# A change to a kernel

A Trainium2 kernel in raw Bass for eight cores. Each change is traced through the code before it is run; then its result is given, and at the end why.

## The inputs

From the reference program:

~~~python
D_MODEL = 2048
BATCH = 8
SEQ = 2048
DEPTH = 1
MEM_LEN = 256
NORM_EPS = 1e-6
MIX_WIDTH = D_MODEL
POOL_WIDTH = MIX_WIDTH // 2
POOL_WINDOWS = (2, 4, 8, 16)
POOL_GROUP = POOL_WIDTH // len(POOL_WINDOWS)
RWKV_WIDTH = MIX_WIDTH - POOL_WIDTH
RWKV_HEAD = 64
RWKV_HEADS = RWKV_WIDTH // RWKV_HEAD
GN_EPS = 64e-5
DECAY_LORA = max(32, int(round(1.8 * RWKV_WIDTH ** 0.5 / 32)) * 32)
AAA_LORA = max(32, int(round(1.8 * RWKV_WIDTH ** 0.5 / 32)) * 32)
GATE_LORA = max(32, int(round(0.6 * RWKV_WIDTH ** 0.8 / 32)) * 32)
SHIFT_COLS = 3 * RWKV_WIDTH + DECAY_LORA + AAA_LORA + GATE_LORA
IN_COLS = POOL_WIDTH + SHIFT_COLS
XATTN_HEADS = 4
XATTN_HEAD_DIM = D_MODEL // XATTN_HEADS
MOE_GROUPS = 4
MOE_EXPERTS_PER_GROUP = 4
MOE_EXPERTS = MOE_GROUPS * MOE_EXPERTS_PER_GROUP
MOE_TOPK = 2
MOE_FF = D_MODEL // 4
kernel_name = "hybrid_pool_rwkv7_memxattn_hmoe"
def setup_inputs(seed: int = 0) -> dict:
    key = jax.random.key(seed)
    ks = iter(jax.random.split(key, 40))
    f32 = jnp.float32
    L, D, C = DEPTH, D_MODEL, RWKV_WIDTH
    def nrm(shape, scale):
        return jax.random.normal(next(ks), shape, f32) * scale
    def gain(shape, base=1.0):
        return base + 0.02 * jax.random.normal(next(ks), shape, f32)
    def unif(shape, lo, hi):
        return jax.random.uniform(next(ks), shape, f32, lo, hi)
    return {
        'x': nrm((BATCH, SEQ, D), 1.0),
        'mem': nrm((BATCH, MEM_LEN, D), 1.0),
        'norm_mix_g': gain((L, D)),
        'w_in': nrm((L, D, IN_COLS), D ** -0.5),
        'pool_w': nrm((L, len(POOL_WINDOWS), POOL_GROUP, POOL_GROUP), POOL_GROUP ** -0.5),
        'pool_scale': gain((L, POOL_WIDTH)),
        'rwkv_mu': unif((L, SHIFT_COLS), 0.0, 1.0),
        'rwkv_w0': unif((L, C), -6.5, -1.5),
        'rwkv_w2': nrm((L, DECAY_LORA, C), 0.5 * DECAY_LORA ** -0.5),
        'rwkv_a0': nrm((L, C), 0.1),
        'rwkv_a2': nrm((L, AAA_LORA, C), AAA_LORA ** -0.5),
        'rwkv_g2': nrm((L, GATE_LORA, C), GATE_LORA ** -0.5),
        'rwkv_k_k': gain((L, C), 0.85),
        'rwkv_k_a': gain((L, C)),
        'rwkv_r_k': nrm((L, RWKV_HEADS, RWKV_HEAD), 0.1),
        'rwkv_ln_w': gain((L, C)),
        'rwkv_ln_b': nrm((L, C), 0.02),
        'w_out': nrm((L, MIX_WIDTH, D), MIX_WIDTH ** -0.5),
        'norm_xattn_g': gain((L, D)),
        'norm_mem_g': gain((L, D)),
        'xattn_w_q': nrm((L, D, D), D ** -0.5),
        'xattn_w_kv': nrm((L, D, 2 * D), D ** -0.5),
        'xattn_w_o': nrm((L, D, D), D ** -0.5),
        'norm_ffn_g': gain((L, D)),
        'moe_w_group': nrm((L, D, MOE_GROUPS), D ** -0.5),
        'moe_b_group': nrm((L, MOE_GROUPS), 0.01),
        'moe_w_expert': nrm((L, D, MOE_EXPERTS), D ** -0.5),
        'moe_b_expert': nrm((L, MOE_EXPERTS), 0.01),
        'moe_w_gate': nrm((L, MOE_EXPERTS, D, MOE_FF), D ** -0.5),
        'moe_w_up': nrm((L, MOE_EXPERTS, D, MOE_FF), D ** -0.5),
        'moe_w_down': nrm((L, MOE_EXPERTS, MOE_FF, D), MOE_FF ** -0.5),
        'norm_final_g': gain((D,)),
    }
~~~

## The kernel

This version passes the check below. Parts that the changes do not touch are left out, as marked.

~~~python
import heapq
import numpy as np
import concourse.bass as bass
import concourse.mybir as mybir
from concourse.bass_utils import run_bass_kernel_spmd
from contextlib import ExitStack
F32 = mybir.dt.float32
BF16 = mybir.dt.bfloat16
I32 = mybir.dt.int32
AF = mybir.ActivationFunctionType
ALU = mybir.AluOpType
AX = mybir.AxisListType
IOA = bass.IndirectOffsetOnAxis
D = 2048
KC = 16
T = 2048
NTT = T // 128
CDEC = float(np.exp(-0.5))
WORDS = 53140
# ... lines 20 to 28 left out
class Buf:
    __slots__ = ("a", "w", "r", "p", "ps")
    def __init__(self, a=None):
        self.a, self.w, self.r, self.p = a, None, [], []
        self.ps = a is not None and a.space == "PSUM"
    def users(self):
        return ([self.w] if self.w is not None else []) + self.r + self.p
    def fresh(self):
        self.r = self.users()
        self.w, self.p = None, []
        return self
class Ring:
    def __init__(self, bufs):
        self.b, self.i = bufs, 0
    def next(self):
        b = self.b[self.i % len(self.b)]
        self.i += 1
        return b.fresh()
# ... lines 47 to 51 left out
class Sched:
    ENG = ("pe", "act", "dve", "pool", "sp")
    def __init__(self, nc, es, pre="", nslots=None):
# ... lines 55 to 57 left out
        self.sem = {e: es.enter_context(nc.semaphore(pre + "s_" + e)) for e in self.ENG}
        self.slots = {e: [es.enter_context(nc.semaphore(f"{pre}d_{e}{i}")) for i in range(n)] for e, n in nslots.items()}
        self.ops = []
        self.regions = []
    def op(self, eng, fn, dur, R=(), W=(), P=(), tbl=None, nbytes=0, after=(), bias=0.0, mode=None):
# ... lines 63 to 65 left out
        pr = set(after)
# ... lines 67 to 88 left out
    def mm(self, items, R=(), W=(), P=(), **kw):
# ... lines 90 to 115 left out
    def act(self, out, in_, func, R=(), W=(), P=(), **kw):
        n = fsz(in_)
        dur = (192 + 0.758 * n) if in_.space == "PSUM" else (203 + 0.833 * n)
        for v in kw.values():
            if not isinstance(v, float):
                dur += 60
        return self.op("act", lambda e: e.activation(out=out, in_=in_, func=func, **kw), dur, R, W, P, tbl=TBL.get(func))
    def tt(self, out, a, b, op, R=(), W=(), P=(), eng="dve"):
        n = fsz(out)
        ps = "PSUM" in (a.space, b.space)
        fast = out.dtype == BF16 and a.dtype == BF16 and b.dtype == BF16
        dur = self._dve(n, ps, fast) * (1.6 if eng == "pool" else 1)
        return self.op(eng, lambda e: e.tensor_tensor(out=out, in0=a, in1=b, op=op), dur, R, W, P)
    def stt(self, out, a, s, b, op0, op1, R=(), W=(), P=(), eng="dve"):
        n = fsz(out)
        dur = self._dve(n, "PSUM" in (a.space, b.space), False) * (1.6 if eng == "pool" else 1)
        return self.op(eng, lambda e: e.scalar_tensor_tensor(out=out, in0=a, scalar=s, in1=b, op0=op0, op1=op1), dur, R, W, P)
    def ts(self, out, a, s1, op0, s2=None, op1=None, R=(), W=(), P=(), eng="dve"):
        n = fsz(out)
        dur = (146 + 1.06 * n) if a.space == "PSUM" else 60 + 0.92 * n
        dur *= 1.6 if eng == "pool" else 1
        kw = dict(out=out, in0=a, scalar1=s1, scalar2=s2, op0=op0)
        if op1 is not None:
            kw["op1"] = op1
        return self.op(eng, lambda e: e.tensor_scalar(**kw), dur, R, W, P)
    def cp(self, out, a, R=(), W=(), P=(), eng="dve"):
        n = fsz(out)
        if eng == "act":
            return self.act(out, a, AF.Copy, R, W, P)
        dur = (146 + 1.06 * n) if a.space == "PSUM" else 60 + 0.6 * n
        return self.op(eng, lambda e: e.tensor_copy(out=out, in_=a), dur, R, W, P)
    def red(self, out, a, op, R=(), W=(), P=()):
        return self.op("dve", lambda e: e.tensor_reduce(out=out, in_=a, axis=AX.X, op=op), 60 + 1.23 * fsz(a), R, W, P)
    def memset(self, out, v, W=(), P=(), eng="dve"):
        return self.op(eng, lambda e: e.memset(out, v), 60 + 0.5 * fsz(out), (), W, P)
    def dma(self, eng, out, in_, R=(), W=(), P=(), **kw):
        n = 1
        for s in out.shape:
            n *= s
        nb = n * (4 if F32 in (out.dtype, in_.dtype) else 2)
        extra = {k: kw.pop(k) for k in list(kw) if k not in ("after", "bias")}
        return self.op(eng, lambda e: e.dma_start(out=out, in_=in_, **extra), 550.0 if eng == "pool" else 60.0, R, W, P, nbytes=nb, **kw)
    def alloc(self, off, n):
        b = Buf()
        for s, e, o in self.regions:
            if s < off + n and off < e:
                b.r += o.users()
        self.regions.append((off, off + n, b))
        return b
    def alias(self, b, subs):
        s, e = next((s, e) for s, e, o in self.regions if o is b)
        for x in subs:
            x.r = b.users()
            self.regions.append((s, e, x))
# ... lines 170 to 249 left out
    def emit(self):
# ... lines 251 to 256 left out
        for o in order:
# ... lines 258 to 278 left out
            for _, s, v, ck in toks:
                if kn.get(id(s), 0) >= v:
                    continue
                waits.append((s, v))
# ... lines 283 to 297 left out
        self.final = [(self.sem[e], cnt[e]) for e in self.ENG if cnt[e]] + [(s, v) for s, v, _ in slot_n.values()]
# ... lines 299 to 305 left out
class Al:
    def __init__(self, S, big, start, end):
        self.S, self.big, self.top, self.end = S, big, start, end
    def _b(self, w):
        b = self.S.alloc(self.top, w)
        a = self.big[:, self.top:self.top + w]
        self.top += w
        assert self.top <= self.end, (self.top, self.end)
        return b, a
    def f32(self, n):
        b, a = self._b(n)
        b.a = a
        return b
    def bf16(self, n):
        b, a = self._b((n + 1) // 2)
        b.a = a.bitcast(BF16)[:, 0:n]
        return b
    def f32s(self, k, n):
        return Ring([self.f32(n) for _ in range(k)])
    def bf16s(self, k, n):
        return Ring([self.bf16(n) for _ in range(k)])
# ... lines 327 to 333 stand in the diff
NCST = 932
QT = 512
HS = [slice(0, 64), slice(64, 128)]
def bc(ap, shape, dim):
    return ap.unsqueeze(dim).to_broadcast(shape)
def build(stop=99, fallback=True):
    nc = bass.Bass("TRN2", target_bir_lowering=False)
    def din(name, shape):
        return nc.dram_tensor(name, list(shape), F32, kind="ExternalInput").ap()
    def dint(name, shape, dt=BF16):
        return nc.dram_tensor(name, list(shape), dt, kind="Internal").ap()
    x = din("x", [T, D])
    mem = din("mem", [256, D])
    w_rkv = din("w_rkv", [24, 128, 2048])
    w_pl = din("w_pl", [8, 128, 2048])
# ... lines 349 to 354 left out
    w_qT = din("w_qT", [D, D])
    w_kv = din("w_kv", [32, 128, 2048])
    w_o = din("w_o", [D, D])
    w_r = din("w_r", [128, 16 * 20])
    b_r = din("b_r", [1, 20])
    wg_l = din("wg_l", [16, 4, 128, 2048])
# ... lines 361 to 367 stand in the diff
    out = nc.dram_tensor("out", [T, D], F32, kind="ExternalOutput").ap()
# ... lines 369 to 377 stand in the diff
        S = Sched(nc, es)
# ... lines 379 to 385 stand in the diff
        mSI, mL = al.bf16(128), al.bf16(64)
# ... lines 387 to 393 stand in the diff
        idx.a, flgi.a = idx.a.bitcast(I32), flgi.a.bitcast(I32)
        sst2 = al.f32s(3, 8)
# ... lines 396 to 414 left out
        S.memset(onesb.a, 1.0, W=[onesb])
# ... lines 416 to 424 left out
        def pvc(name, j=0):
            c = PV[name] + j
# ... lines 427 to 459 stand in the diff
        def rstd_from(st):
            S.act(st.a[:, 1:2], st.a[:, 0:1], AF.Ln, R=[st, pv], P=[st], scale=1.0 / D, bias=pvc("epsn"))
            return S.act(st.a[:, 2:3], st.a[:, 1:2], AF.Exp, R=[st], P=[st], scale=-0.5)
        def evac(dst, ps, R, W=(), P=()):
            tog[0] += 1
            if tog[0] % 2:
                return S.act(dst, ps, AF.Copy, R=R, W=W, P=P)
# ... lines 467 to 495 stand in the diff
        Wp = m.bf16s(2, 1024)
        Np = m.bf16s(2, QT)
        Zr, Sb = m.f32s(2, 64), m.bf16s(4, 64)
        bonr = m.f32s(2, QT)
# ... lines 500 to 565 stand in the diff
                lo = 2 * sh - 1
                S.tt(dst.a[:, lo:16 + QT], src.a[:, lo:16 + QT], src.a[:, lo - sh:16 + QT - sh], ALU.add, R=[src], W=[dst])
                src, sh, n = dst, sh * 2, n + 1
# ... lines 569 to 575 left out
            if cc == 1:
                pw3 = r3(st_["pw"].a, 2)
                for db in range(2):
# ... lines 579 to 581 left out
                    mx = mixr.next()
                    S.act(mx.a, b.a, AF.Copy, R=[b, pv], W=[mx], scale=pvc("pool_scale", gi * 2 + db))
# ... lines 584 to 611 stand in the diff
            S.op("dve", lambda e: e.tensor_tensor_scan(out=tC.a, data0=rmask.a, data1=tS.a, initial=0.0, op0=ALU.mult, op1=ALU.add), 1260.0,
                 R=[rmask, tS], W=[tC])
# ... lines 614 to 620 left out
            S.act(tP.a, tC.a, AF.Exp, R=[tC], W=[tP], scale=CDEC)
            n3 = r3(tN.a, 8)
# ... lines 623 to 629 stand in the diff
            S.tt(B3[:, :, 0:64], r3(tA.a, 8), r3(tP.a, 8), ALU.mult, R=[tA, tP], P=[BK])
            S.tt(B3[:, :, 64:128], r3(tX.a, 8), r3(tP.a, 8), ALU.mult, R=[tX, tP], P=[BK])
# ... lines 632 to 640 left out
        def quad(dst, lf, rf, n, st=True, sp_=True, cr=range(8)):
            return [(dst(h, c), lf(h, c), rf(h, c), st, sp_) for c in cr for h in range(2)]
        def st_solve(u):
            U = units[u]
            AR, BK, vb = U["AR"], U["BK"], U["vb"]
            A3, B3, V3 = r3(AR.a, 8), r3(BK.a, 8), r3(vb.a, 8)
            NB, KB = NBr.next(), KBr.next()
# ... lines 648 to 672 left out
            V_3, K3, T3 = r3(tr[0].a, 8), r3(KB.a, 8), None
# ... lines 674 to 696 left out
            S.mm(quad(lambda h, c: P8[HS[h], c, 0:64], lambda h, c: NB3[HS[h], c, 0:64], lambda h, c: TB3[HS[h], c, :], 64) +
                 quad(lambda h, c: P8[HS[h], c, 64:128], lambda h, c: NB3[HS[h], c, 0:64], lambda h, c: NB3[HS[h], c, 64:128], 64), R=[NB, tr[1]], W=[pair])
# ... lines 699 to 713 stand in the diff
                cza = bkc.a[:, 64 * (c + 1) % 512:64 * (c + 1) % 512 + 64]
                it = [(cza[HS[h], :], B3[HS[h], c, :], K3[HS[h], c, 0:64], True, False) for h in range(2)]
                it += [(cza[HS[h], :], C3[HS[h], c, :], V3[HS[h], c, :], False, Sp is None) for h in range(2)]
# ... lines 717 to 723 stand in the diff
                    S.stt(Z.a, chain["Z"].a, chain["G"][0], cza, ALU.mult, ALU.add, R=[chain["Z"], chain["G"][1], bkc], W=[Z])
                it = []
                for h in range(2):
# ... lines 727 to 729 left out
                    it.append((y, K3[HS[h], c, 0:64], N3[HS[h], c, 64:128], Sp is None, False))
                    it.append((y, V3[HS[h], c, :], K3[HS[h], c, 64:128], False, True))
# ... lines 732 to 744 stand in the diff
            S.act(ysq.a, b.a, AF.Ln, R=[b, pv], W=[ysq], scale=1.0 / 64, bias=pvc("epsg"))
            S.act(ysq.a, ysq.a, AF.Exp, R=[ysq], W=[ysq], scale=-0.5)
# ... lines 747 to 760 stand in the diff
                if 2 <= u:
                    st_chain(u - 2)
                    st_y(u - 2)
                if 1 <= u <= 32:
                    st_solve(u - 1)
# ... lines 766 to 850 stand in the diff
            h2T = d_.f32(16 * 128)
            wrg = d_.f32(16 * 32)
# ... lines 853 to 877 left out
            def routing(bt, lgb, rsb):
# ... lines 879 to 942 left out
                for j in range(4):
                    o_ = b.a[:, j * 24:(j + 1) * 24]
# ... lines 945 to 962 left out
            def recast(o):
                nj[0] += 1
                while (nj[1] - len(ejobs)) * 120 < nj[0] * nj[1] and ejobs:
                    d_, s_, bs = ejobs.pop(0)
                    S.dma("pool", d_, s_, P=[bs], after=[o])
            for tt in range(NTT):
                rows = slice(tt * 128, (tt + 1) * 128)
                (hbb, hq), st = hbs[tt % 3], sst.next()
# ... lines 971 to 981 stand in the diff
                for db in range(4):
                    b = dps.next()
                    ds_ = slice(db * 512, (db + 1) * 512)
# ... lines 985 to 993 left out
                hT3 = r3(hT.a, 16)
                transposes([xb.a[:, k * 128:(k + 1) * 128] for k in range(16)], hT3, [xb], P=[hT], ring=dps)
# ... lines 996 to 1002 stand in the diff
                              accum_out=st.a[:, 4 + h:5 + h])
                S.op("dve", lambda e, st=st: e.reciprocal(out=st.a[:, 8:12], in_=st.a[:, 4:8]), 100.0, R=[st], P=[st])
                for h in range(4):
                    S.ts(Eb.a[:, h * 256:(h + 1) * 256], E32.a[:, h * 256:(h + 1) * 256], st.a[:, 8 + h:9 + h], ALU.mult, R=[E32, st], P=[Eb])
                ET3 = r3(ET.a, 8)
                transposes([Eb.a[:, k * 128:(k + 1) * 128] for k in range(8)], ET3, [Eb], P=[ET], ring=dps)
# ... lines 1009 to 1015 stand in the diff
                S.act(jka, hb, AF.Square, R=hq, W=[E32], P=[st], accum_out=st.a[:, 12:13])
                S.act(st.a[:, 13:14], st.a[:, 12:13], AF.Ln, R=[st, pv], P=[st], scale=1.0 / D, bias=pvc("epsn"))
# ... lines 1018 to 1036 left out
        if stop >= 5:
# ... lines 1038 to 1043 left out
            S.ts(idf.a, tb[:, :, 1], -1e6, ALU.mult, 1e6, ALU.add, R=[tab], W=[idf])
            S.tt(idf.a, idf.a, tb[:, :, 0], ALU.add, R=[idf, tab], W=[idf])
            S.cp(idx.a, idf.a, R=[idf], W=[idx])
# ... lines 1047 to 1062 stand in the diff
            eps_ = Ring(bank)
            outd = [Buf() for _ in range(24)]
            bk, XE = {}, {}
# ... lines 1066 to 1068 left out
            def gather(b):
# ... lines 1070 to 1077 left out
                dst = []
# ... lines 1079 to 1098 left out
            def finish_bucket(b):
                y, yq, ei = bk[b]
                st = sst2.next()
# ... lines 1102 to 1109 left out
            for e in range(16):
                bs = members(e)
# ... lines 1112 to 1117 left out
                for ffc in range(4):
                    pg, pu = eps_.next(), eps_.next()
                    for k, pp in ((0, pg), (1, pu)):
                        w = piece(k, e, ffc)
                        w3 = r3(w.a, 16)
# ... lines 1123 to 1127 left out
                for db in range(4):
                    w = piece(2, e, db)
                    w3 = r3(w.a, 4)
                    ds_ = slice(db * 512, (db + 1) * 512)
                    for j, b in enumerate(bs):
                        y, yq, _ = bk[b]
# ... lines 1134 to 1147 left out
        if stop >= 5 and fallback:
            fv = nc.values_load(flgi.a[0:1, 0:1], min_val=0, max_val=1, skip_runtime_bounds_check_because="a comparison gives 0 or 1")
            with nc.If(fv > 0):
                with nc.Fori(0, NTT) as it:
# ... lines 1152 to 1154 left out
                    y, xn, XT, gt, hid, sb = f_.f32(D), f_.bf16(D), f_.bf16(D), f_.f32(16), f_.bf16(512), f_.bf16(128)
# ... lines 1156 to 1170 left out
                    for e in range(16):
                        ws = []
# ... lines 1173 to 1177 left out
                        for f in range(4):
                            fs = slice(f * 128, (f + 1) * 128)
                            bs = [bank2.next(), bank2.next()]
# ... lines 1181 to 1185 left out
                        for db in range(4):
                            b = bank2.next()
                            ds_ = slice(db * 512, (db + 1) * 512)
# ... lines 1189 to 1205 left out
def host_consts(inp):
# ... lines 1207 to 1209 left out
    def col(v, n):
        return np.ascontiguousarray(np.asarray(v, f).reshape(n, 128).T)
    mu = np.asarray(inp["rwkv_mu"][0], f)
    for k, src, n in (("pool_scale", "pool_scale", 8), ("w0", "rwkv_w0", 8), ("a0", "rwkv_a0", 8), ("k_k", "rwkv_k_k", 8), ("k_a", "rwkv_k_a", 8),
                      ("ln_w", "rwkv_ln_w", 8), ("ln_b", "rwkv_ln_b", 8), ("r_k", "rwkv_r_k", 8)):
# ... lines 1215 to 1230 left out
    tt = np.arange(16)
    for gi, w in enumerate((2, 4, 8, 16)):
# ... lines 1233 to 1237 left out
    for c in range(20):
        cst[c::32, 912 + c] = 1.0
    rm = np.ones((128, QT), f)
# ... lines 1241 to 1247 stand in the diff
    f = np.float32
    w_in = np.asarray(inp["w_in"][0], f)
    def blocks(w):
        n = w.shape[1] // 128
        return w.reshape(16, 128, n, 128).transpose(2, 1, 0, 3).reshape(n, 128, 2048)
    shared = dict(
        w_pl=blocks(w_in[:, 0:1024]), w_rkv=blocks(w_in[:, 1024:4096]), w_lo=w_in[:, 4096:4384].reshape(16, 128, 288).transpose(1, 0, 2).reshape(128, 16 * 288),
# ... lines 1255 to 1267 left out
def kernel(**inputs):
    inp = {k: np.asarray(v) for k, v in inputs.items()}
# ... lines 1270 to 1273 left out
~~~

## The check

Each version is built for the chip and then run in the instruction-level simulator with its race detector on. The run must end, and the outputs must be finite and agree with the reference within bounds. A version can fail by a data race, a semaphore race, a deadlock, NaN or inf, wrong values, a read of memory that it has not written, or a refusal by the build. The simulator fills memory that was never written with NaN and refuses most reads of bytes that still belong to an earlier tile. The race detector takes semaphore waits and drains, with what follows from them, as order. Queue order serves between TensorE's matmuls and transposes, except in the row-tile case below; on another engine it does not order a compute instruction's write after an earlier compute instruction's read, whatever the distance. It also counts as data races, when nothing orders them, two engines on one PSUM bank and 32-partition quadrant, reads included; two matmuls from different row tiles of one tiling mode into one bank and quadrant; and two Pool instructions in which different Q7 cores both read or both write the same 16 partitions, the cores being counted from each operand's start partition. A wait on an engine's compute instruction covers its earlier compute instructions. Most reads of SBUF or PSUM bytes last written under another tensor's name are refused, padding included.

## Change 1, to the kernel above

~~~diff
--- before.py
+++ after.py
@@ -327,7 +327,7 @@
 def r3(ap, a):
     return ap.rearrange("p (a b) -> p a b", a=a)
 PV = dict(pool_scale=0, mu_rkv=8, mu_lo=32, w0=35, a0=43, k_k=51, k_a=59, ln_w=67, ln_b=75, r_k=83, nmu=91, nw0=118, na0=126, omka=134, one=142, tiny=143, epsg=144, epsn=145, cneg=146)
-EXM = 24
+EXM, ERC = 12, 40
 NPV = 91
 NPVT = 148
 CST = dict(ident=0, blk1=128, mSI=256, mL=384, i64=448, cent=512, rcnt=576, LT=640, iota=768, iop=896, i20=900, sm4=912)
@@ -361,7 +361,7 @@
     wu_l = din("wu_l", [16, 4, 128, 2048])
     wd_l = din("wd_l", [16, 4, 128, 2048])
     gB = din("gB", [4, 128, D])
-    gcol = din("gcol", [128, 32])
+    gcol = din("gcol", [128, 64])
     pvd = din("pv", [128, NPV])
     cst = din("cst", [128, NCST])
     rmask_d = din("rmask", [128, QT])
@@ -369,9 +369,8 @@
     mixd = dint("mixd", [4, 128, 16, QT])
     h2_s = dint("h2_s", [T, D], F32)
     gat_s = dint("gat_s", [T, 16], F32)
-    kvc = dint("kvc", [32, 128, 2048])
-    wqc = dint("wqc", [16, 128, 2048])
-    woc = dint("woc", [16, 128, 2048])
+    qkd = dint("qkd", [128, 4, 16, 256])
+    vod = dint("vod", [128, 8, D])
     wec = [dint(n, [16, 4, 128, 2048]) for n in ("wgc", "wuc", "wdc")]
     wel = (wg_l, wu_l, wd_l)
     with ExitStack() as es:
@@ -379,7 +378,7 @@
         big = es.enter_context(nc.sbuf_tensor("big", [128, WORDS], F32))[:]
         psum = es.enter_context(nc.psum_tensor("ps", [128, 4096], F32))[:]
         bank = [Buf(psum[:, i * 512:(i + 1) * 512]) for i in range(8)]
-        CONST_W = 1480
+        CONST_W = 1512
         al = Al(S, big, 0, CONST_W)
         identf, blk1 = al.f32(128), al.f32(128)
         identb, i64b, cent = al.bf16(128), al.bf16(64), al.bf16(64)
@@ -387,7 +386,7 @@
         rmask = al.bf16(QT)
         rcnt = al.f32(64)
         pv = al.f32(NPVT)
-        gc = al.f32(32)
+        gc = al.f32(64)
         LTb, onesb = al.bf16(128), al.bf16(128)
         iota, iop, i20, sm4 = al.f32(128), al.f32(1), al.f32(4), al.f32(20)
         run, tab, idf, idx, flg, flgi = al.f32(24), al.f32(120), al.f32(24), al.f32(24), al.f32(1), al.f32(1)
@@ -427,33 +426,37 @@
             return pv.a[:, c:c + 1]
         m = Al(S, big, CONST_W, WORDS)
         HN_OFF = m.top
-        hn_all = m.bf16(16 * T)
-        hnT = r3(hn_all.a, 16)
-        hnq = [Buf() for _ in range(4)]
-        wring = m.bf16s(5, 2048)
-        pring = m.bf16s(2, 2048)
+        hnr = m.bf16s(2, 16 * QT)
+        AC_OFF = m.top
+        xt1, xn1 = m.f32(D), m.bf16(D)
+        memT = m.bf16(16 * 256)
+        KVr = m.bf16s(2, 4 * 256)
+        cw = m.bf16s(6, 1024)
+        stg = m.bf16s(2, 512)
+        WR_OFF = m.top
+        wring = m.bf16s(6, 2048)
+        pwr = m.bf16s(2, 512)
         qsh = [m.f32(513) for _ in range(3)]
         zr = [m.f32s(2, QT) for _ in range(3)]
         pb_ = [m.f32(16 + QT) for _ in range(2)]
         pta, ptb = m.f32(16 + QT), m.f32(16 + QT)
         pooled = m.bf16s(2, QT)
-        pwr = m.bf16s(2, 512)
-        CFREE = m.top
-        lo1, sg1, sg2 = m.bf16(T), m.bf16(T), m.bf16(T)
+        lo1r, sg1r, sg2r = m.bf16s(2, QT), m.bf16s(2, QT), m.bf16s(2, QT)
         lw, lv, g2a, g2b = m.bf16(1024), m.bf16(1024), m.bf16(1024), m.bf16(1024)
-        lo1q, sg1q, sg2q = [[Buf() for _ in range(4)] for _ in range(3)]
-        for b_, subs in ((hn_all, hnq), (lo1, lo1q), (sg1, sg1q), (sg2, sg2q)):
-            S.alias(b_, subs)
+        shb, pbb = m.f32(32), m.f32(128)
+        shq, pbq = [Buf() for _ in range(27)], [Buf() for _ in range(8)]
+        S.alias(shb, shq)
+        S.alias(pbb, pbq)
+        sts = m.f32s(4, 8)
         W_OFF = m.top
         a_ = Al(S, big, W_OFF, WORDS)
-        gBt = a_.f32(D)
-        xts = a_.f32s(2, D)
-        xns = a_.bf16s(2, D)
-        junk = a_.bf16(D)
-        sts = a_.f32s(4, 8)
-        S.dma("sp", gBt.a, gB[0], W=[gBt])
-        psr = Ring(bank)
+        first = [(a_.f32(D), a_.bf16(D)) for _ in range(3)]
         tog = [0]
+        pair = Buf(psum[:, 0:1024])
+        pair.r = bank[0].users() + bank[1].users()
+        s1 = bank[2].fresh()
+        pr = Ring(bank[3:7])
+        bky = bank[7].fresh()
         def rstd_of(src, srcbuf, st, jk):
             S.act(jk.a, src, AF.Square, R=[srcbuf], W=[jk], P=[st], accum_out=st.a[:, 0:1])
             return rstd_from(st)
@@ -467,29 +470,45 @@
             return S.cp(dst, ps, R=R, W=W, P=P)
         def transposes(srcs, dst3, R, W=(), P=(), ring=None):
             for q in range(len(srcs) // 4):
-                b = (ring or psr).next()
+                b = (ring or pr).next()
                 S.mm([(b.a[:, j * 128:(j + 1) * 128], srcs[q * 4 + j], identb.a, True, True) for j in range(4)], R=R + [identb], W=[b])
                 evac(dst3[:, q * 4:q * 4 + 4], r3(b.a, 4), R=[b], W=W, P=P)
-        for i in range(NTT):
-            xt, xn, st = xts.next(), xns.next(), sts.next()
-            S.dma("sp", xt.a, x[i * 128:(i + 1) * 128, :], W=[xt])
-            rstd_of(xt.a, xt, st, junk)
-            S.stt(xn.a, xt.a, st.a[:, 2:3], gBt.a, ALU.mult, ALU.mult, R=[xt, st, gBt], W=[xn])
-            transposes([xn.a[:, k * 128:(k + 1) * 128] for k in range(16)], hnT[:, :, i * 128:(i + 1) * 128], [xn], P=[hnq[i // 4]])
+        def norm_tile(src, xt, xn, g0, dst3, dbuf):
+            xt.fresh(), xn.fresh()
+            st = sts.next()
+            S.dma("sp", xt.a, src, W=[xt])
+            rstd_of(xt.a, xt, st, xn)
+            S.act(xn.a, xt.a, AF.Copy, R=[xt, st], W=[xn], scale=st.a[:, 2:3])
+            for q in range(4):
+                b = pr.next()
+                S.mm([(b.a[:, j * 128:(j + 1) * 128], xn.a[:, (q * 4 + j) * 128:(q * 4 + j + 1) * 128], identb.a, True, True) for j in range(4)], R=[xn, identb], W=[b])
+                S.tt(dst3[:, q * 4:q * 4 + 4], r3(b.a, 4), bc(gc.a[:, g0 + q * 4:g0 + q * 4 + 4], [128, 4, 128], 2), ALU.mult, R=[b, gc], P=[dbuf])
+        hn = {}
+        def st_norm(i):
+            q = i // 4
+            if i % 4 == 0:
+                hn[q] = hnr.next()
+            xt, xn = first[i] if i < 3 else (xt1, xn1)
+            norm_tile(x[i * 128:(i + 1) * 128, :], xt, xn, 32, r3(hn[q].a, 16)[:, :, (i % 4) * 128:(i % 4 + 1) * 128], hn[q])
         S.memset(lw.a[64:128, :], 0.0, P=[lw])
         S.memset(lv.a[0:64, :], 0.0, P=[lv])
         S.memset(g2b.a, 0.0, W=[g2b])
-        for q in range(4):
-            S.memset(sg2.a[:, q * QT:(q + 1) * QT], 0.0, W=[sg2q[q]])
+        for b_ in sg2r.b:
+            S.memset(b_.a, 0.0, W=[b_])
+        S.memset(shb.a, 0.0, W=shq)
+        S.memset(pbb.a, 0.0, W=pbq)
         S.dma("pool", lw.a[0:64, :], w2, P=[lw])
         S.dma("pool", lv.a[64:128, :], a2, P=[lv])
         S.dma("pool", g2a.a, g2[0:128, :], W=[g2a])
         S.dma("pool", g2b.a[0:32, :], g2[128:160, :], R=[g2b], W=[g2b])
+        for i in range(4):
+            st_norm(i)
         tS, tA, tC, tP, tN, tK, tX, tQ = [m.f32(QT) if i != 4 else m.f32(8 * 65) for i in range(8)]
         ARr = m.bf16s(3, 1024)
         BKr = m.bf16s(2, 1024)
         vbr = m.bf16s(2, QT)
-        GLr = m.f32s(4, 8)
+        GLr = [m.f32s(2, 8) for _ in range(8)]
+        Zc, Sc = [m.f32(64) for _ in range(8)], [m.bf16(64) for _ in range(8)]
         NBr, KBr = m.bf16s(2, 1024), m.bf16s(2, 1024)
         TVr, TBr, TKr = [m.bf16s(2, QT) for _ in range(3)]
         TTr = m.bf16s(1, QT)
@@ -500,66 +519,60 @@
         ysq = m.f32(QT)
         mixr = m.bf16s(3, QT)
         M_TOP = m.top
-        pair = Buf(psum[:, 0:1024])
-        pair.r = bank[0].users() + bank[1].users()
-        s1 = bank[2].fresh()
-        pr = Ring(bank[3:7])
-        bky = bank[7].fresh()
         def proj(wb, wap, n, tq):
             b = pr.next()
+            hnT = r3(hn[tq].a, 16)
             for g in range(4):
-                S.mm([(b.a[0:n, :], wap[:, kc, 0:n], hnT[:, kc, tq * QT:(tq + 1) * QT], kc == 0, kc == 15) for kc in range(4 * g, 4 * g + 4)],
-                     R=[wb, hnq[tq]], W=[b] if g == 0 else (), P=[b] if g else ())
+                S.mm([(b.a[0:n, :], wap[:, kc, 0:n], hnT[:, kc, :], kc == 0, kc == 15) for kc in range(4 * g, 4 * g + 4)],
+                     R=[wb, hn[tq]], W=[b] if g == 0 else (), P=[b] if g else ())
             return b
-        def shifted(b, n, typ, tq, mu, nmu, z):
+        def shifted(b, n, typ, j, mu, nmu, z):
             q = qsh[typ]
-            if tq == 0:
-                S.memset(q.a[0:n, 0:1], 0.0, W=[q])
-            else:
-                S.cp(q.a[0:n, 0:1], q.a[0:n, QT:QT + 1], R=[q], W=[q])
+            c = shb.a[0:n, j:j + 1]
+            S.cp(q.a[0:n, 0:1], c, R=[shq[j]], W=[q])
             S.act(q.a[0:n, 1:QT + 1], b.a[0:n, :], AF.Copy, R=[b, pv], P=[q], scale=mu)
             S.stt(z.a[0:n, :], b.a[0:n, :], nmu, q.a[0:n, 0:QT], ALU.mult, ALU.add, R=[b, q, pv], W=[z])
-        def wload(ring, src):
-            w = ring.next()
+            S.cp(c, q.a[0:n, QT:QT + 1], R=[q], W=[shq[j]])
+        def wload(src):
+            w = wring.next()
             S.dma("pool", w.a, src, W=[w])
             return w
-        lo_w = [wring.next() for _ in range(3)]
         wl3 = w_lo.rearrange("p (k n) -> p k n", k=16)
-        for w_, (c0, n) in zip(lo_w, ((0, 128), (128, 128), (256, 32))):
-            S.dma("pool", r3(w_.a, 16)[:, :, 0:n], wl3[:, :, c0:c0 + n], W=[w_])
-        for tq in range(4):
-            ts_ = slice(tq * QT, (tq + 1) * QT)
-            for bi, n in enumerate((128, 128, 32)):
-                b = proj(lo_w[bi], r3(lo_w[bi].a, 16), n, tq)
+        lo1q, sg1q, sg2q = {}, {}, {}
+        def st_lora(tq):
+            lo1q[tq], sg1q[tq], sg2q[tq] = lo1r.next(), sg1r.next(), sg2r.b[tq % 2]
+            lo1, sg1, sg2 = lo1q[tq], sg1q[tq], sg2q[tq]
+            for bi, (c0, n) in enumerate(((0, 128), (128, 128), (256, 32))):
+                w_ = wring.next()
+                S.dma("pool", r3(w_.a, 16)[:, :, 0:n], wl3[:, :, c0:c0 + n], W=[w_])
+                b = proj(w_, r3(w_.a, 16), n, tq)
                 z = zr[bi].next()
-                shifted(b, n, bi, tq, pv.a[0:n, PV["mu_lo"] + bi:PV["mu_lo"] + bi + 1], pv.a[0:n, PV["nmu"] + 24 + bi:PV["nmu"] + 25 + bi], z)
+                shifted(b, n, bi, 24 + bi, pv.a[0:n, PV["mu_lo"] + bi:PV["mu_lo"] + bi + 1], pv.a[0:n, PV["nmu"] + 24 + bi:PV["nmu"] + 25 + bi], z)
                 if bi == 0:
-                    S.act(lo1.a[64:128, ts_], z.a[64:128, :], AF.Copy, R=[z], P=[lo1q[tq]])
+                    S.act(lo1.a[64:128, :], z.a[64:128, :], AF.Copy, R=[z], P=[lo1])
                     S.act(z.a[0:64, :], z.a[0:64, :], AF.Exp, R=[z], W=[z], scale=-2.0)
                     S.act(z.a[0:64, :], z.a[0:64, :], AF.Ln, R=[z, pv], W=[z], bias=pvc("one")[0:64])
                     S.act(z.a[0:64, :], z.a[0:64, :], AF.Exp, R=[z], W=[z], scale=-1.0)
-                    S.ts(lo1.a[0:64, ts_], z.a[0:64, :], 2.0, ALU.mult, -1.0, ALU.add, R=[z], P=[lo1q[tq]])
+                    S.ts(lo1.a[0:64, :], z.a[0:64, :], 2.0, ALU.mult, -1.0, ALU.add, R=[z], P=[lo1])
                 else:
-                    dst, dq = ((sg1, sg1q), (sg2, sg2q))[bi - 1]
+                    dst = (sg1, sg2)[bi - 1]
                     S.act(z.a[0:n, :], z.a[0:n, :], AF.Exp, R=[z], W=[z], scale=-1.0)
                     S.act(z.a[0:n, :], z.a[0:n, :], AF.Ln, R=[z, pv], W=[z], bias=pvc("one")[0:n])
-                    S.act(dst.a[0:n, ts_], z.a[0:n, :], AF.Exp, R=[z], P=[dq[tq]], scale=-1.0)
+                    S.act(dst.a[0:n, :], z.a[0:n, :], AF.Exp, R=[z], W=[dst], scale=-1.0)
         def pool_piece(k, st_):
-            gi, r = divmod(k, 8)
-            tq, cc = divmod(r, 2)
+            tq, r = divmod(k, 8)
+            gi, cc = divmod(r, 2)
             w = (2, 4, 8, 16)[gi]
-            if r == 0:
-                st_["w"] = [wload(pring, w_pl[gi * 2 + c]) for c in range(2)]
+            if cc == 0:
                 st_["pw"] = pwr.next()
                 S.dma("pool", r3(st_["pw"].a, 2), pool_w[gi].rearrange("(c p) d -> p c d", p=128), W=[st_["pw"]])
-            wb = st_["w"][cc]
+            wb = wload(w_pl[r])
             b = proj(wb, r3(wb.a, 16), 128, tq)
             p = pb_[cc]
-            if tq == 0:
-                S.memset(p.a[:, 0:16], 0.0, W=[p])
-            else:
-                S.cp(p.a[:, 0:16], p.a[:, QT:QT + 16], R=[p], W=[p])
+            pc = pbb.a[:, r * 16:(r + 1) * 16]
+            S.cp(p.a[:, 0:16], pc, R=[pbq[r]], W=[p])
             S.act(p.a[:, 16:16 + QT], b.a, AF.Copy, R=[b], P=[p])
+            S.cp(pc, p.a[:, QT:QT + 16], R=[p], W=[pbq[r]])
             src, sh, n = p, 1, 0
             while sh < w:
                 dst = (pta, ptb)[n % 2]
@@ -584,28 +597,25 @@
                     S.dma("sp", mixd[tq][:, gi * 2 + db, :], mx.a, R=[mx], P=[mixq[tq]])
         mixq = [Buf() for _ in range(4)]
         pst = {}
-        units = [dict(hp=u // 4, q=u % 4) for u in range(32)]
+        units = [dict(hp=u % 8, q=u // 8) for u in range(32)]
         marks = []
         def st_proj(u):
             U = units[u]
             hp, q = U["hp"], U["q"]
-            if q == 0:
-                U["w"] = [wload(wring, w_rkv[t * 8 + hp]) for t in (1, 0, 2)]
-            else:
-                U["w"] = units[u - 1]["w"]
+            U["w"] = [wload(w_rkv[t * 8 + hp]) for t in (1, 0, 2)]
             for i, t in enumerate((1, 0, 2)):
                 b = proj(U["w"][i], r3(U["w"][i].a, 16), 128, q)
                 z = zr[t].next()
-                shifted(b, 128, t, q, pvc("mu_rkv", t * 8 + hp), pvc("nmu", t * 8 + hp), z)
+                shifted(b, 128, t, t * 8 + hp, pvc("mu_rkv", t * 8 + hp), pvc("nmu", t * 8 + hp), z)
                 U["rkv"[t]] = z
         def st_prep(u):
             U = units[u]
             hp, q = U["hp"], U["q"]
-            cs, tsl = slice(hp * 128, (hp + 1) * 128), slice(q * QT, (q + 1) * QT)
+            cs = slice(hp * 128, (hp + 1) * 128)
             k, r, v = U["k"], U["r"], U["v"]
             for t, lx, bias in ((tS, lw, "nw0"), (tA, lv, "na0")):
                 b = pr.next()
-                S.mm([(b.a, lx.a[:, cs], lo1.a[:, tsl], True, True)], R=[lx, lo1q[q]], W=[b])
+                S.mm([(b.a, lx.a[:, cs], lo1q[q].a, True, True)], R=[lx, lo1q[q]], W=[b])
                 S.act(t.a, b.a, AF.Exp, R=[b, pv], W=[t], scale=-1.0, bias=pvc(bias, hp))
                 S.act(t.a, t.a, AF.Ln, R=[t, pv], W=[t], bias=pvc("one"))
                 S.act(t.a, t.a, AF.Exp, R=[t], W=[t], scale=-1.0)
@@ -623,7 +633,7 @@
             S.act(n3[:, :, 1:65], r3(tC.a, 8), AF.Exp, R=[tC], P=[tN], scale=-CDEC)
             S.tt(tX.a, tX.a, k.a, ALU.mult, R=[tX, k], W=[tX])
             S.tt(tA.a, tA.a, tK.a, ALU.mult, R=[tA, tK], W=[tA])
-            AR, BK, vb, GL = ARr.next(), BKr.next(), vbr.next(), GLr.next()
+            AR, BK, vb, GL = ARr.next(), BKr.next(), vbr.next(), GLr[hp].next()
             U.update(AR=AR, BK=BK, vb=vb, GL=GL)
             A3, B3 = r3(AR.a, 8), r3(BK.a, 8)
             S.stt(A3[:, :, 0:64], r3(tK.a, 8), -1.0, n3[:, :, 0:64], ALU.mult, ALU.mult, R=[tK, tN], P=[AR])
@@ -699,15 +709,14 @@
             S.act(A3[:, :, 0:64], P8[:, :, 0:64], AF.Copy, R=[pair], P=[AR])
             S.tt(A3[:, :, 64:128], P8[:, :, 64:128], A3[:, :, 64:128], ALU.add, R=[pair, AR], P=[AR])
             U.update(NB=NB, KB=KB, TV=tr[0], TB=tr[1], TK=tr[2])
-        chain = dict(S=None, Z=None, G=None)
+        chains = [dict(S=None, Z=None, G=None) for _ in range(8)]
         def st_chain(u):
             U = units[u]
             A3, N3, K3, V3, B3, C3 = [r3(U[n].a, 8) for n in ("AR", "NB", "KB", "TV", "TB", "TK")]
             AR, NB, KB, TV, TB, TK, GL = [U[n] for n in ("AR", "NB", "KB", "TV", "TB", "TK", "GL")]
             Y3 = r3(bky.a, 8)
             bky.fresh()
-            if U["q"] == 0:
-                chain.update(S=None, Z=None, G=None)
+            hp, chain = U["hp"], chains[U["hp"]]
             for c in range(8):
                 Sp = chain["S"]
                 bkc = bky if c < 7 else pr.next()
@@ -717,7 +726,7 @@
                 if Sp is not None:
                     it += [(cza[HS[h], :], A3[HS[h], c, 0:64], Sp.a[HS[h], :], False, True) for h in range(2)]
                 S.mm(it, R=[KB, TV, TB, TK, AR] + ([Sp] if Sp else []), P=[bkc])
-                Z = Zr.next()
+                Z = Zr.next() if c < 7 else Zc[hp].fresh()
                 if Sp is None:
                     S.cp(Z.a, cza, R=[bkc], W=[Z])
                 else:
@@ -732,13 +741,13 @@
                 it = [it[i] for i in ((0, 3, 1, 4, 2, 5) if Sp is not None else (0, 2, 1, 3))]
                 S.mm(it, R=[AR, NB, KB, TV] + ([Sp] if Sp else []), P=[bky])
                 marks.append(S.ops[-1])
-                Sn = Sb.next()
+                Sn = Sb.next() if c < 7 else Sc[hp].fresh()
                 S.act(Sn.a, Z.a, AF.Copy, R=[Z, GL], W=[Sn], scale=GL.a[:, c:c + 1])
                 chain.update(S=Sn, Z=Z, G=(GL.a[:, c:c + 1], GL))
         def st_y(u):
             U = units[u]
             hp, q = U["hp"], U["q"]
-            cs, tsl = slice(hp * 128, (hp + 1) * 128), slice(q * QT, (q + 1) * QT)
+            cs = slice(hp * 128, (hp + 1) * 128)
             S.act(ysq.a, bky.a, AF.Square, R=[bky], W=[ysq])
             b = pr.next()
             S.mm([(b.a, blk1.a, ysq.a, True, True)], R=[blk1, ysq], W=[b])
@@ -747,14 +756,73 @@
             S.tt(ysq.a, bky.a, ysq.a, ALU.mult, R=[bky, ysq], W=[ysq])
             S.stt(ysq.a, ysq.a, pvc("ln_w", hp), U["bon"].a, ALU.mult, ALU.add, R=[ysq, U["bon"], pv], W=[ysq])
             b = pr.next()
-            S.mm([(b.a, g2a.a[:, cs], sg1.a[:, tsl], True, False), (b.a, g2b.a[:, cs], sg2.a[:, tsl], False, True)],
+            S.mm([(b.a, g2a.a[:, cs], sg1q[q].a, True, False), (b.a, g2b.a[:, cs], sg2q[q].a, False, True)],
                  R=[g2a, g2b, sg1q[q], sg2q[q]], W=[b])
             mx = mixr.next()
             S.stt(mx.a, ysq.a, pvc("ln_b", hp), b.a, ALU.add, ALU.mult, R=[ysq, b, pv], W=[mx])
             S.dma("sp", mixd[q][:, 8 + hp, :], mx.a, R=[mx], P=[mixq[q]])
         n3 = r3(tN.a, 8)
         S.memset(n3[:, :, 0:1], 1.0, P=[tN])
+        wed = [[[Buf() for _ in range(4)] for _ in range(16)] for _ in range(3)]
+        ejobs = [(wec[k][e][c], wel[k][e][c], wed[k][e][c]) for e in range(16) for k in range(3) for c in range(4)][:ERC * 4]
+        qkq, voq = [Buf() for _ in range(4)], [Buf() for _ in range(4)]
+        mT3 = r3(memT.a, 16)
+        def cpiece(src):
+            w = cw.next()
+            S.dma("pool", w.a, src, W=[w])
+            return w
+        def spill(b, dst, dq, gain=None):
+            s_ = stg.next()
+            if gain is None:
+                evac(s_.a, b.a, R=[b], W=[s_])
+            else:
+                S.tt(r3(s_.a, 2), r3(b.a, 2), bc(gain, [128, 2, 256], 2), ALU.mult, R=[b, gc], W=[s_])
+            S.dma("sp", dst, s_.a if gain is None else r3(s_.a, 2), R=[s_], P=[dq])
+        def c_steps():
+            for i in range(2):
+                norm_tile(mem[i * 128:(i + 1) * 128, :], xt1, xn1, 48, mT3[:, :, i * 128:(i + 1) * 128], memT)
+                yield
+            for h in range(4):
+                kv = []
+                for t in range(2):
+                    KV = KVr.next()
+                    kv.append(KV)
+                    for jp in range(2):
+                        b = pr.next()
+                        for i in range(2):
+                            for g in range(2):
+                                w = cpiece(w_kv[t * 16 + h * 4 + jp * 2 + i][:, g * 1024:(g + 1) * 1024])
+                                w3 = r3(w.a, 8)
+                                S.mm([(b.a[:, i * 256:(i + 1) * 256], w3[:, k, :], mT3[:, g * 8 + k, :], g + k == 0, g * 8 + k == 15) for k in range(8)],
+                                     R=[w, memT], P=[b])
+                        evac(r3(KV.a, 4)[:, jp * 2:jp * 2 + 2, :], r3(b.a, 2), R=[b], P=[KV])
+                        yield
+                K3, V3 = r3(kv[0].a, 4), r3(kv[1].a, 4)
+                for half in range(2):
+                    ws = [cpiece(w_qT[(h * 4 + i) * 128:(h * 4 + i + 1) * 128, half * 1024:(half + 1) * 1024]) for i in range(4)]
+                    for cp_ in range(0, 8, 2):
+                        b = pr.next()
+                        for c in (cp_, cp_ + 1):
+                            o_ = b.a[:, (c - cp_) * 256:(c - cp_ + 1) * 256]
+                            S.mm([(o_, ws[i].a[:, c * 128:(c + 1) * 128], K3[:, i, :], i == 0, i == 3) for i in range(4)], R=ws + [kv[0]], P=[b])
+                        c = half * 8 + cp_
+                        spill(b, qkd[:, h, c:c + 2, :], qkq[h], gc.a[:, c:c + 2])
+                        yield
+                for half in range(2):
+                    ws = [cpiece(w_o[(h * 4 + i) * 128:(h * 4 + i + 1) * 128, half * 1024:(half + 1) * 1024]) for i in range(4)]
+                    for mc in range(2):
+                        for db in range(2):
+                            b = pr.next()
+                            S.mm([(b.a, V3[:, i, mc * 128:(mc + 1) * 128], ws[i].a[:, db * 512:(db + 1) * 512], i == 0, i == 3) for i in range(4)],
+                                 R=ws + [kv[1]], W=[b])
+                            d0 = half * 1024 + db * 512
+                            spill(b, vod[:, h * 2 + mc, d0:d0 + 512], voq[h])
+                            yield
         if stop >= 2:
+            st_lora(0)
+            cg = c_steps()
+            NS = 82
+            done = 0
             for u in range(32 + 2):
                 if u < 32:
                     st_proj(u)
@@ -766,85 +834,42 @@
                 if u < 32:
                     pool_piece(u, pst)
                     st_prep(u)
-        kvd, wqd, wod = [[Buf() for _ in range(n)] for n in (32, 16, 16)]
-        wed = [[[Buf() for _ in range(4)] for _ in range(16)] for _ in range(3)]
-        jobs = [(kvc[j], w_kv[j], kvd[j]) for j in range(32)]
-        jobs += [(wqc[j], w_qT[j * 128:(j + 1) * 128, :], wqd[j]) for j in range(16)]
-        jobs += [(woc[j], w_o[j * 128:(j + 1) * 128, :], wod[j]) for j in range(16)]
-        ejobs = [(wec[k][e][c], wel[k][e][c], wed[k][e][c]) for e in range(16) for k in range(3) for c in range(4)]
-        jobs += ejobs[:EXM * 4]
+                    q, r = divmod(u, 8)
+                    if q < 3:
+                        if r in (2, 3, 4, 5):
+                            st_norm((q + 1) * 4 + r - 2)
+                        elif r == 6:
+                            st_lora(q + 1)
+                    if stop >= 3:
+                        while done < NS and done * 31 < NS * (u - 0.5):
+                            next(cg, None)
+                            done += 1
+        for ji, (d_, s_, bs) in enumerate(ejobs[:EXM * 4]):
+            S.dma("pool", d_, s_, P=[bs], after=[marks[ji * 232 // (EXM * 4)]])
         ejobs = ejobs[EXM * 4:]
-        for ji, (d_, s_, bs) in enumerate(jobs):
-            S.dma("pool", d_, s_, P=[bs], after=[marks[ji * 232 // len(jobs)]])
-        if stop >= 3:
-            c_ = Al(S, big, HN_OFF, HN_OFF + 16384)
-            QK, VO = c_.bf16(16 * 1024), c_.bf16(8 * D)
-            QK3, VO3 = r3(QK.a, 16), r3(VO.a, 8)
-            c_ = Al(S, big, HN_OFF + 16384, CFREE)
-            KVT, memT = c_.bf16(32 * 256), c_.bf16(16 * 256)
-            KV3, mT3 = r3(KVT.a, 32), r3(memT.a, 16)
-            cw = c_.bf16s(7, 2048)
-            mst = c_.f32s(2, 8)
-            cps = Ring(bank[3:6])
-            cm = Al(S, big, HN_OFF, HN_OFF + 8192)
-            mx_, mg, mn_ = cm.f32(D), cm.f32(D), cm.bf16(D)
-            mj = cm.bf16(D)
-            S.dma("sp", mg.a, gB[1], W=[mg])
-            for i in range(2):
-                mx_.fresh(), mn_.fresh()
-                st = mst.next()
-                S.dma("sp", mx_.a, mem[i * 128:(i + 1) * 128, :], W=[mx_])
-                rstd_of(mx_.a, mx_, st, mj)
-                S.stt(mn_.a, mx_.a, st.a[:, 2:3], mg.a, ALU.mult, ALU.mult, R=[mx_, st, mg], W=[mn_])
-                transposes([mn_.a[:, k * 128:(k + 1) * 128] for k in range(16)], mT3[:, :, i * 128:(i + 1) * 128], [mn_], P=[memT], ring=cps)
-            for o_ in (QK, VO):
-                for b_ in (mx_, mg, mn_, mj):
-                    o_.r += b_.users()
-            def cload(src, dep):
-                w = cw.next()
-                S.dma("sp", w.a, src, R=[dep], W=[w])
-                return w
-            for j in range(0, 32, 2):
-                b = cps.next()
-                for i in range(2):
-                    w = cload(kvc[j + i], kvd[j + i])
-                    w3 = r3(w.a, 16)
-                    for g in range(2):
-                        S.mm([(b.a[:, i * 256:(i + 1) * 256], w3[:, kc, :], mT3[:, kc, :], kc == 0, kc == 15) for kc in range(8 * g, 8 * g + 8)],
-                             R=[w, memT], P=[b])
-                evac(KV3[:, j:j + 2, :], r3(b.a, 2), R=[b], P=[KVT])
+        if stop >= 4:
+            QK, VO = Al(S, big, HN_OFF, HN_OFF + 8192).bf16(16 * 1024), Al(S, big, AC_OFF, AC_OFF + 8192).bf16(8 * D)
+            QKh, VOh = [[Buf() for _ in range(4)] for _ in range(2)]
+            S.alias(QK, QKh)
+            S.alias(VO, VOh)
+            QK4, VO3 = QK.a.rearrange("p (h c m) -> p h c m", h=4, c=16), r3(VO.a, 8)
+            wo_ = Al(S, big, WR_OFF, WR_OFF + 16384).bf16(16 * D)
+            wok = [Buf() for _ in range(16)]
+            for i in range(16):
+                b_ = S.alloc(WR_OFF + i * 1024, 1024)
+                wok[i].r = b_.users()
+                S.regions.append((WR_OFF + i * 1024, WR_OFF + (i + 1) * 1024, wok[i]))
+            wo3 = r3(wo_.a, 16)
             for h in range(4):
-                ws = [cload(wqc[h * 4 + i], wqd[h * 4 + i]) for i in range(4)]
-                for cp_ in range(0, 16, 2):
-                    b = cps.next()
-                    tog[0] += 1
-                    for c in (cp_, cp_ + 1):
-                        o_ = b.a[:, (c - cp_) * 256:(c - cp_ + 1) * 256]
-                        S.mm([(o_, ws[i].a[:, c * 128:(c + 1) * 128], KV3[:, h * 4 + i, :], i == 0, i == 3) for i in range(4)], R=ws + [KVT], P=[b])
-                    for c in (cp_, cp_ + 1):
-                        o_ = b.a[:, (c - cp_) * 256:(c - cp_ + 1) * 256]
-                        if tog[0] % 2:
-                            S.act(QK3[:, c, h * 256:(h + 1) * 256], o_, AF.Copy, R=[b, gc], P=[QK], scale=gc.a[:, c:c + 1])
-                        else:
-                            S.ts(QK3[:, c, h * 256:(h + 1) * 256], o_, gc.a[:, c:c + 1], ALU.mult, R=[b, gc], P=[QK])
+                S.dma("sp", VO3[:, 2 * h:2 * h + 2, :], vod[:, 2 * h:2 * h + 2, :], R=[voq[h]], W=[VOh[h]])
             for h in range(4):
-                ws = [cload(woc[h * 4 + i], wod[h * 4 + i]) for i in range(4)]
-                for mc in range(2):
-                    for db in range(4):
-                        b = cps.next()
-                        S.mm([(b.a, KV3[:, 16 + h * 4 + i, mc * 128:(mc + 1) * 128], ws[i].a[:, db * 512:(db + 1) * 512], i == 0, i == 3) for i in range(4)],
-                             R=ws + [KVT], W=[b])
-                        evac(VO3[:, h * 2 + mc, db * 512:(db + 1) * 512], b.a, R=[b], P=[VO])
-        if stop >= 4:
-            wo_ = Al(S, big, WORDS - 16384, WORDS).bf16(16 * D)
-            wok = [Buf() for _ in range(16)]
-            S.alias(wo_, wok)
-            wo3 = r3(wo_.a, 16)
-            d_ = Al(S, big, HN_OFF + 16384, WORDS - 16384)
+                S.dma("sp", QK4[:, h], qkd[:, h], R=[qkq[h]], W=[QKh[h]])
+            d2 = Al(S, big, AC_OFF + 8192, WR_OFF)
+            d_ = Al(S, big, WR_OFF + 16384, WORDS)
+            mxr = Ring([d2.bf16(16 * 128), d_.bf16(16 * 128)])
             hbs = [(d_.f32(D), [Buf() for _ in range(4)]) for _ in range(3)]
             for b_, subs in hbs:
                 S.alias(b_, subs)
-            mxr = d_.bf16s(2, 16 * 256)
             xb, hT = d_.bf16(D), d_.bf16(D)
             E32, Eb, ET = d_.f32(1024), d_.bf16(1024), d_.bf16(1024)
             jka = E32.a.bitcast(BF16)
@@ -971,11 +996,10 @@
                 hb = hbb.a
                 for b_ in hq:
                     b_.fresh()
-                if tt % 2 == 0:
-                    mxb = mxr.next()
-                    q_, o_ = divmod(tt * 128, QT)
-                    S.dma("sp", r3(mxb.a, 16), mixd[q_][:, :, o_:o_ + 256], R=[mixq[q_]], W=[mxb])
-                m3 = r3(mxb.a, 16)[:, :, (tt % 2) * 128:(tt % 2) * 128 + 128]
+                mxb = mxr.next()
+                q_, o_ = divmod(tt * 128, QT)
+                S.dma("sp", r3(mxb.a, 16), mixd[q_][:, :, o_:o_ + 128], R=[mixq[q_]], W=[mxb])
+                m3 = r3(mxb.a, 16)
                 S.dma("sp", hb, x[rows, :], W=hq)
                 if tt % 4 == 0:
                     lgb, rsb = LG.next(), rsd.next()
@@ -996,7 +1020,7 @@
                 E32.fresh(), Eb.fresh(), ET.fresh()
                 for half in range(2):
                     b = dps.next()
-                    S.mm([(b.a, hT3[:, kc, :], QK3[:, kc, half * 512:(half + 1) * 512], kc == 0, kc == 15) for kc in range(16)], R=[hT, QK], W=[b])
+                    S.mm([(b.a, hT3[:, kc, :], QK4[:, half * 2:half * 2 + 2, kc, :], kc == 0, kc == 15) for kc in range(16)], R=[hT] + QKh[half * 2:half * 2 + 2], W=[b])
                     for i in range(2):
                         h = half * 2 + i
                         S.act(E32.a[:, h * 256:(h + 1) * 256], b.a[:, i * 256:(i + 1) * 256], AF.Exp, R=[b, st], P=[E32, st], scale=st.a[:, 2:3],
@@ -1009,7 +1033,7 @@
                 for db in range(4):
                     b = dps.next()
                     ds_ = slice(db * 512, (db + 1) * 512)
-                    S.mm([(b.a, ET3[:, k, :], VO3[:, k, ds_], k == 0, k == 7) for k in range(8)], R=[ET, VO], W=[b])
+                    S.mm([(b.a, ET3[:, k, :], VO3[:, k, ds_], k == 0, k == 7) for k in range(8)], R=[ET] + VOh, W=[b])
                     S.tt(hb[:, ds_], b.a, hb[:, ds_], ALU.add, R=[b, hq[db]], W=[hq[db]])
                     recast(S.ops[-1])
                 S.dma("sp", h2_s[rows, :], hb, R=hq, W=[h2d[tt]])
@@ -1047,16 +1071,17 @@
             S.red(flg.a, run.a, ALU.max, R=[run], W=[flg])
             S.ts(flg.a, flg.a, 128.0, ALU.is_gt, R=[flg], W=[flg])
             S.cp(flgi.a, flg.a, R=[flg], W=[flgi])
-            wx = Al(S, big, WORDS - 16384, WORDS)
+            wx = Al(S, big, WR_OFF, WR_OFF + 16384)
             wxr = Ring([wx.bf16(2048) for _ in range(16)])
-            e_ = Al(S, big, CONST_W, WORDS - 16384)
+            e_ = Al(S, big, HN_OFF, WR_OFF)
             XEr = Ring([e_.bf16(16 * 384) for _ in range(5)])
+            xn = e_.bf16(D)
+            hidr = e_.bf16s(2, 4 * 384)
+            e_ = Al(S, big, WR_OFF + 16384, WORDS)
+            sbr = e_.bf16s(2, 384)
             ys = [(e_.f32(D), [Buf() for _ in range(4)]) for _ in range(6)]
             for b_, subs in ys:
                 S.alias(b_, subs)
-            xn = e_.bf16(D)
-            hidr = e_.bf16s(2, 4 * 384)
-            sbr = e_.bf16s(2, 384)
             jkb = e_.bf16(D)
             gL = e_.f32(D)
             S.dma("sp", gL.a, gB[2], W=[gL])
@@ -1241,7 +1266,7 @@
     rm[:, ::64] = 0.0
     w_r = np.concatenate([inp["moe_w_group"][0], inp["moe_w_expert"][0]], 1).astype(f)
     b_r = np.concatenate([inp["moe_b_group"][0], inp["moe_b_expert"][0]])[None, :].astype(f)
-    gcol = np.concatenate([col(inp["norm_xattn_g"][0], 16), col(inp["norm_ffn_g"][0], 16)], 1)
+    gcol = np.concatenate([col(inp[n][0], 16) for n in ("norm_xattn_g", "norm_ffn_g", "norm_mix_g", "norm_mem_g")], 1)
     return dict(gB=gBh, pv=pvh, cst=cst, rmask=rm, gcol=gcol, w_r=w_r.reshape(16, 128, 20).transpose(1, 0, 2).reshape(128, 320), b_r=b_r)
 def make_in_maps(inp, cores):
     c = host_consts(inp)
~~~

### Trace

1. The hunks, in order.
 - Constants: `EXM, ERC = 12, 40`, `gcol` at 64 columns, `CONST_W` 1512.
 - DRAM: `kvc`, `wqc`, `woc` leave; `qkd` [128,4,16,256] and `vod` [128,8,D] arrive.
 - SBUF: `hnr` is a ring of two quarters; `memT`, `KVr`, `cw`, `stg` join the mixer arena; `lo1r`, `sg1r`, `sg2r` become rings; carries `shb`, `pbb` appear.
 - PSUM: `pair`, `s1`, `pr`, `bky` are made earlier; `norm_tile` uses `pr` (banks 3 to 6).
 - Units run quarter-major, with `chains`, `GLr[hp]`, `Zc`, `Sc` per head pair.
 - `c_steps` computes QK and VO products as a generator and spills them to DRAM.
 - The main loop adds `st_norm`, `st_lora` and `next(cg, None)`; stage 4 reloads `QK` and `VO` and moves `wo_`, `mxr`.
 - The MoE arena is laid out again; the host packs four gains.

2. Space, in words. `HN_OFF` is 1512 and `hnr` takes 8192, so `AC_OFF` is 9704. Then 2048+1024+2048+1024+3072+512 = 9728 gives `WR_OFF` 19432. From `wring` to `sts`: 6144+512+1539+3072+1056+1056+512+1536+2048+160+32 = 17667, so `W_OFF` is 37099. From `tS` to `mixr`: 4104+1536+1024+512+128+512+256+2048+1536+256+1024+512+128+128+1024+512+768 = 16008. The top is 53107, or 212428 bytes, against 53140 words. It fits. The three `first` pairs end at 46315.

3. Do `tS` and its neighbours overwrite `first` too early? `for i in range(4): st_norm(i)` precedes `tS, tA, ...`, so `b.r += o.users()` in `alloc` sees those readers. Closed.

4. Gains: the host order is xattn, ffn, mix, mem, so mix starts at column 32 and mem at 48. The calls pass 32 and 48. The load of `gc` is in lines left out.

5. Is `hnr` refilled while still read? At q = 1, r = 2 (u = 10), `st_norm(8)` opens `hn[2]` in the slot of `hn[0]`. The last use of `hn[0]` is at u = 7, in `proj` for `st_proj(7)` and `pool_piece(7)`. `fresh()` carries those readers. At u = 14 `st_lora(2)` reads `hn[2]`, after `st_norm(11)` at u = 13. Closed.

6. `sg2r.b[tq % 2]` is taken without `fresh()`, but its write uses `W=[dst]`. For tq = 2 the writing call is at u = 14, while the last reader of quarter 0 is `st_y(7)` at u = 9. Rows 32 to 127 keep the zeros of the memset. Closed.

7. Carries. `shifted` copies `c` into `q.a[0:n, 0:1]` and stores column `QT` back with `W=[shq[j]]`. Indices are 0 to 23 for rkv and 24 to 26 for lora, and there are 27 Bufs. `pbq[r]` has 8. All start at zero from `S.memset(shb.a, 0.0, W=shq)` and its twin. Closed.

8. Chain state. For hp = 0 at q = 0, c = 7 writes `Zc[0]` and `Sc[0]`. At u = 8, c = 0 reads them with the GL of u = 0. `GLr[0]` has two slots and is reused only at u = 16, when `st_chain(8)` is already listed (u = 10). Closed.

9. PSUM groups in `c_steps`. The K/V step holds two 256-column groups in one bank; the i = 0 group finishes before the i = 1 group starts, in listed order. The Trainium skill's PSUM page says a first matmul clears the bits of the whole bank but no data, so this listed order keeps the finished columns. How the scheduler orders `P=[b]` accesses is in lines left out.

10. Does the loop run every generator step? Yields: two for `norm_tile`; per h, 2·2 = 4 for K/V, 2·4 = 8 for the QK product, and 2·2·2 = 8 for the VO product. That is 2 + 4·20 = 82, matching `NS = 82`, so 82 `next` calls are needed to reach the last yield.

11. The pacing line is `while done < NS and done * 31 < NS * (u - 0.5)`. It stands at the indentation of `st_prep(u)`, under `if u < 32`. By hand:
 - u = 0: 0 < -41 is false, no step.
 - u = 1: the bound is 41; 0 and 31 pass, 62 does not, so done = 2.
 - u = 16: the bound is 1271; 40·31 = 1240 passes and 41·31 = 1271 is not below it, so done = 41.
 - u = 31: the bound is 82·30.5 = 2501; 80·31 = 2480 passes, making done 81; 81·31 = 2511 does not.

 At u = 32 and 33 the block is skipped. Is there a drain afterwards? The next printed line is `for ji, (d_, s_, bs) in enumerate(ejobs[:EXM * 4])`, and `cg` is not used again. So 81 of 82 steps are issued.

12. The missing step is h = 3, half = 1, mc = 1, db = 1. Its matmul and `spill(b, vod[:, h * 2 + mc, d0:d0 + 512], voq[h])`, with d0 = 1536, are never created. `vod[:, 7, 1536:2048]` therefore has no writer. It is an `Internal` tensor under its own name, and no other printed line writes it.

13. Who reads those bytes? Stage 4: `S.dma("sp", VO3[:, 2 * h:2 * h + 2, :], vod[:, 2 * h:2 * h + 2, :], R=[voq[h]], ...)` at h = 3 covers row 7 whole. `voq[3]` holds the other seven spills, so nothing hangs and no race arises; the load reads the fill value. Then `(b.a, ET3[:, k, :], VO3[:, k, ds_], ...)` at db = 3, k = 7 would multiply by it. If the load lets it through, every token's `hb[:, 1536:2048]` becomes NaN, and the Square sum over the row spreads it to the FFN norm and the output.

14. Remaining places. `QK4[:, half * 2:half * 2 + 2, kc, :]` is [128,2,256] against a 512-column output: equal counts, in one bank. VO takes 8192 words from `AC_OFF`, and `d2` has 1536 for its 1024. `qkd` is complete, since its steps for h = 3 come before the VO ones. Marks: the largest index is 47·232//48 = 227, below 256.

15. `ejobs` is cut to `ERC * 4` = 160 of 192, so 32 pieces (part of expert 13, then 14 and 15) are never recast. Whether `piece` falls back to `wel` is in lines left out. It would matter only after stage 4.

16. Forecast. The pacing fault is arithmetic and certain on every schedule; the expert cut is uncertain and later. Space, rings and carries close. The first visible effect should be NaN, loaded from the unwritten part of `vod` into `VO` and on through the attention output. A report naming the unwritten read itself is the nearest alternative.

Verdict before the run: it produces NaN or inf (chance of passing: 4 in 100).

### Result

The version produced NaN or inf.

~~~text
NonfiniteError: vod has 65536 nan elements, 12.5%
~~~

## Trying a fix

Steps 10 to 13 found it. The message's 65536 NaN elements are 128·512, the one missing spill of step 12; 12.5% is their share of step 13's load of `vod[:, 6:8, :]`. A repair must exhaust `cg` before stage 4; draining after the loop leaves the pacing alone.

~~~diff
--- before.py
+++ after.py
@@ -845,4 +845,7 @@
                             next(cg, None)
                             done += 1
+        if stop >= 3:
+            for _ in cg:
+                pass
         for ji, (d_, s_, bs) in enumerate(ejobs[:EXM * 4]):
             S.dma("pool", d_, s_, P=[bs], after=[marks[ji * 232 // (EXM * 4)]])
~~~

The drain issues step 82, so `vod[:, 7, 1536:2048]` gets its writer and `voq[3]` its eighth spill before the stage 4 load is listed. The step takes one bank of `pr` and one slot of `stg`, and loads no new weights, so no space total moves. The remaining risk is the cut of `ejobs` to 160 of 192, which the NaN may have hidden: `piece` is left out, and likely reads `wel` for pieces not recast. Chance of passing: 77 in 100.

The patched version passed the check.

The run confirms that issuing the 82nd step removes the NaN; the patched version was not run on a chip. The patch cures the fault and leaves the pacing alone. It lists that step after the units instead of among them. Another place to mend is the bound `NS * (u - 0.5)`. The forecast guessed at `piece`, which is left out; the pass shows only that the cut of `ejobs` does not fail this check.

## Why change 1 failed

The deciding rule comes from the code: a generator runs only as far as it is called, so every step must be issued before its output is loaded. Before the change the loops over `j` and `h` ran to their own ends and wrote all of `VO` in place, so no block depended on pacing. A chip would be harmed too, since no instruction computes that block and the attention output takes whatever DRAM held (not run).

The trace in hindsight. The forecast was right, and by the real cause. Steps 10 to 12 decided it and hold. Step 13's spread of NaN into `hb` and the output was not shown: the message stops at `vod`.

The pass of the patched version bears on doubts it shares with the failing one. The cut `[:ERC * 4]` in step 15, the `P=[b]` order in step 9 and the gain load in step 4 all stand there unchanged and pass the check. Those three points rested on left-out lines, and the pass shows only that they do no harm under the check.

To carry over. When a block of work becomes a generator paced by a loop, count its yields and evaluate the pacing test at the last trip; without a drain after the loop, that trip must bring the steps issued to the full count.
